# A change to a kernel

A Trainium2 kernel in raw Bass. Each change is traced through the code before it is run; then its result is given, and at the end why.

## The inputs

From the reference program:

~~~python
D_MODEL = 1024
BATCH = 1
SEQ = 512
DEPTH = 1
ATT_HEADS = 8
ATT_HEAD_DIM = 64
IDX_HEADS = 8
IDX_HEAD_DIM = 64
TOPK_MAX = 256
Q_BLOCK = 128
RET_HEADS = 4
RET_HEAD_DIM = 128
RET_CHUNK = 128
ROPE_THETA = 10000.0
ATT_WIDTH = ATT_HEADS * ATT_HEAD_DIM
RET_WIDTH = RET_HEADS * RET_HEAD_DIM
MIX_WIDTH = ATT_WIDTH + RET_WIDTH
IN_SPLITS = (ATT_WIDTH, ATT_WIDTH, ATT_WIDTH, IDX_HEADS * IDX_HEAD_DIM, IDX_HEAD_DIM, IDX_HEADS,
             RET_WIDTH, RET_WIDTH, RET_WIDTH, RET_WIDTH)
IN_WIDTH = sum(IN_SPLITS)
N_GROUPS = 4
EXPERTS_PER_GROUP = 8
N_EXPERTS = N_GROUPS * EXPERTS_PER_GROUP
EXPERT_TOPK = 2
D_EXPERT = 256
N_MOD = 6
EPS = 1e-6
kernel_name = 'hybrid_dsa_retention_hmoe_block'
_drawn_inputs = setup_inputs
def setup_inputs(seed: int = 0) -> dict:
    key = jax.random.key(seed)
    ks = jax.random.split(key, 20)
    f32 = jnp.float32
    nrm = lambda k, shape, s: jax.random.normal(k, shape, f32) * s
    L = DEPTH
    x = jax.random.normal(ks[0], (BATCH, SEQ, D_MODEL), f32)
    c = jax.random.normal(ks[1], (BATCH, D_MODEL), f32)
    positions = (jax.random.randint(ks[2], (BATCH, 1), 0, 1024) + jnp.arange(SEQ)[None, :]).astype(jnp.int32)
    return {
        'x': x,
        'c': c,
        'positions': positions,
        'g_pre_mix': 1.0 + nrm(ks[3], (L, D_MODEL), 0.05),
        'w_ada': nrm(ks[4], (L, D_MODEL, N_MOD * D_MODEL), 0.5 * D_MODEL ** -0.5),
        'b_ada': nrm(ks[5], (L, N_MOD * D_MODEL), 0.02),
        'w_in': nrm(ks[6], (L, D_MODEL, IN_WIDTH), D_MODEL ** -0.5),
        'w_out': nrm(ks[7], (L, MIX_WIDTH, D_MODEL), MIX_WIDTH ** -0.5),
        'g_post_mix': 1.0 + nrm(ks[8], (L, D_MODEL), 0.05),
        'g_pre_ffn': 1.0 + nrm(ks[9], (L, D_MODEL), 0.05),
        'w_group': nrm(ks[10], (L, D_MODEL, N_GROUPS), D_MODEL ** -0.5),
        'b_group': nrm(ks[11], (L, N_GROUPS), 0.01),
        'w_expert': nrm(ks[12], (L, D_MODEL, N_EXPERTS), D_MODEL ** -0.5),
        'b_expert': nrm(ks[13], (L, N_EXPERTS), 0.01),
        'w_gate_exp': nrm(ks[14], (L, N_EXPERTS, D_MODEL, D_EXPERT), D_MODEL ** -0.5),
        'w_up_exp': nrm(ks[15], (L, N_EXPERTS, D_MODEL, D_EXPERT), D_MODEL ** -0.5),
        'w_down_exp': nrm(ks[16], (L, N_EXPERTS, D_EXPERT, D_MODEL), D_EXPERT ** -0.5),
        'g_post_ffn': 1.0 + nrm(ks[17], (L, D_MODEL), 0.05),
    }
def setup_inputs(seed=0):
    import zlib
    import numpy as np
    out = dict(_drawn_inputs(seed))
    spreads = {}
    factors = {'b_group': 3.057, 'b_expert': 2.802, 'g_post_ffn': 3.832}
    for name, (base, spread) in spreads.items():
        noise = np.random.default_rng([zlib.crc32(name.encode()), seed]).standard_normal(out[name].shape)
        drawn = base * np.exp(spread * noise) if base else spread * noise
        out[name] = __import__('jax').numpy.asarray(drawn.astype(out[name].dtype))
    for name, factor in factors.items():
        out[name] = (out[name] * factor).astype(out[name].dtype)
    return out
~~~

## The kernel

This version passes the check below. Parts that the changes do not touch are left out, as marked.

~~~python
from contextlib import ExitStack
import math
import numpy as np
import concourse.bass as bass
from concourse import mybir
P = 128
D = 1024
S = 512
NB = S // P
KD = D // P
HEADS, DH = 8, 64
RHEADS, RDH = 4, 128
# ... lines 13 to 22 left out
MAGIC = 1.5 * 2.0 ** 23
TWO_PI = (6.28125, 0.0019350051879882812, 3.019916050268e-07)
HALF = P // 2
# ... lines 26 to 47 left out
GU_LANDED = {p: sum(64 if q in SOON else 32 for q in ORDER[:POS[p] + 1] if GU_SLOT[q] == GU_SLOT[p]) for p in ORDER}
# ... lines 49 to 52 left out
NOBODY = 8 * S
# ... lines 54 to 64 left out
I32 = mybir.dt.int32
U32 = mybir.dt.uint32
COL = {"qa": 0, "ka": 512, "va": 1024, "qi": 1536, "kw": 2048, "qr": 2120, "kr": 2632, "vr": 3144, "gr": 3656}
KW = DH + HEADS
KINDS = ["qi", "kw", "ka", "qa", "va", "qr", "kr", "vr", "gr"]
TURNED = ("qi", "kw", "ka", "qa", "qr", "kr")
def last_block(kind):
    return 0 if kind == "kw" else NB - 1
PROJECTED = [(kind, b) for kind in KINDS for b in range(last_block(kind) + 1)]
ITEMS = ([("ada", 0), ("ada", 1), ("ada", 2), ("ada", 3), ("in", "qi"), ("in", "kw"), ("ada", 4), ("in", "ka"),
          ("ada", 5), ("in", "qa"), ("ada", 6), ("in", "va"), ("ada", 7), ("in", "qr"), ("ada", 8), ("in", "kr"),
# ... lines 76 to 78 left out
ADA_BESIDE = {kind: 4 + i for i, kind in enumerate(k for k in KINDS if k != "kw")}
C_ID, C_CAUSAL, C_LT, C_ONES, C_TRIG, C_IOTA = 0, 128, 256, 384, 512, 516
# ... lines 81 to 85 left out
C_ZERO = C_EPS + 1
NCONST = C_ZERO + 1
def shape_constants():
    c = np.zeros((P, NCONST), np.float32)
    i = np.arange(P)
    c[:, C_ID:C_ID + P] = np.eye(P)
    c[:, C_CAUSAL:C_CAUSAL + P] = np.where(i[None, :] <= i[:, None], 0.0, NEG)
    c[:, C_LT:C_LT + P] = i[:, None] < i[None, :]
# ... lines 94 to 100 stand in the diff
    part, far, a, s = i // HALF, i // 32 % 2, i // 4 % 8, i % 4
    c[:, C_ROW:C_ROW + P] = 2 * (32 * far + 8 * s + a) + part + 1
    c[:, C_EPS] = EPS
    g = 1.0 - 2.0 ** (-5.0 - np.arange(RHEADS))
    diff = np.arange(S)[None, None, :] - i[:, None, None]
    decay = np.where(diff >= 0, np.exp(np.log(g)[None, :, None] * np.maximum(diff, 0)), 0.0) * RDH ** -0.5
    pair = (np.arange(NB)[None, :, None] * P + i[:, None, None]) * 2 + np.arange(2)[None, None, :]
    c[:, C_PAIR:C_PAIR + 2 * NB] = pair.reshape(P, 2 * NB) - NOBODY
    e = np.arange(NE)
    c[:, C_KEY:C_KEY + NE] = NE - 1 - e + np.where(e < FIXED, 2.0 * NE * S * (FIXED - e), 0.0)
    return c, decay.reshape(P, RHEADS * S).astype(np.float32)
IHEADS = [(b, h) for b in range(1, NB) for h in range(HEADS)]
AHEADS = [(b, h) for b in range(NB) for h in range(HEADS)]
class Plan:
    def __init__(self):
        self.bank, self.before, last = {}, {}, {}
        self.tp, self.sc, self.rope, self.unit, self.scores = {}, {}, {}, {}, 0
        self.v = {}
        def use(name, bank, width=1):
            self.bank[name] = bank
            self.before[name] = [last[b] for b in range(bank, bank + width) if b in last]
            for b in range(bank, bank + width):
# ... lines 123 to 139 left out
        idx_from, att_from, ret_from = units.index(("ka", 1)), units.index(("va", 0)), units.index(("gr", 0))
        for n, (s, b) in enumerate(units):
            name = ("unit", s, b)
            if (s, b) == ("ka", 0):
                use(("kwback",), 7)
            self.unit[name] = n
            use(name, n % 2)
            step(*name)
            if s in TURNED:
                self.rope[name] = len(self.rope)
# ... lines 150 to 178 left out
            if s in ("ka", "va", "kr") and b == NB - 1:
                m = {"ka": 2, "va": 3, "kr": 4}[s]
# ... lines 181 to 199 left out
        use(("table",), 7)
# ... lines 201 to 208 left out
def build(nc, t, out):
    plan = Plan()
    steps = plan.steps
    with ExitStack() as ctx:
        def sb(name, words, dt=F32, parts=P):
            return ctx.enter_context(nc.sbuf_tensor(name, [parts, words], dt))
        def sem(name):
            return ctx.enter_context(nc.semaphore(name))
        psum = ctx.enter_context(nc.psum_tensor("psum", [P, 8 * 512], F32))
        ps = [psum[:, i * 512:(i + 1) * 512] for i in range(8)]
        ring = sb("ring", RING * SLOT)
        xs = sb("xs", NB * D)
        hT = sb("hT", KD * S)
        work = sb("work", 4 * 2048 + 512)
        both_bufs = sb("both_bufs", 2048 + 2560)
        ropebuf, retbuf = both_bufs[:, 0:2048], both_bufs[:, 2048:4608]
        rows = sb("rows", 4 * D)
        accB, G1, S2, T2 = (rows[:, i * D:(i + 1) * D] for i in range(4))
        score = sb("score", P * (2 + 3 + 4))
        cst = sb("cst", NCONST)
# ... lines 229 to 234 left out
        ctl = sb("ctl", NOV + 1 + NE, I32)
        gix = sb("gix", 1, U32)
        six = sb("six", 1, U32)
        x3 = xs[:, :].rearrange("p (b d) -> p b d", b=NB)
        hT3 = hT[:, :].rearrange("p (k t) -> p k t", k=KD)
        ident = cst[:, C_ID:C_ID + P]
        ones = cst[:, C_ONES:C_ONES + P]
        qaT = work[:, 0:2048].rearrange("p (c t) -> p c t", c=4)
        kaT = work[:, 2048:4096].rearrange("p (c t) -> p c t", c=4)
        va = work[:, 4096:6144].rearrange("p (b e) -> p b e", b=NB)
        qiT = work[:, 6144:8192].rearrange("p (c t) -> p c t", c=4)
# ... lines 246 to 256 stand in the diff
        mixA = work[:, 6144:8192].rearrange("p (c t) -> p c t", c=4)
        Rsb = work[:, 0:2048].rearrange("p (b e) -> p b e", b=NB)
        def tail(s):
# ... lines 260 to 264 left out
        into.update(qr=qrT, kr=krT)
# ... lines 266 to 268 left out
        def gate_and_up(s):
            if s < RING:
                return ring[:, s * SLOT:s * SLOT + 2 * KD * F]
            return (rows[:, :], both_bufs[:, 0:2 * KD * F], xs[:, 0:2 * KD * F])[s - RING]
# ... lines 273 to 277 left out
        def cols(at, n):
            return sm[:, at:at + n]
# ... lines 280 to 304 left out
        x_ss, x_r, x_n = sem("x_ss"), sem("x_r"), sem("x_n")
        wout_done = sem("wout_done")
# ... lines 307 to 314 stand in the diff
        relu_ready, relu_used = sem("relu_ready"), sem("relu_used")
        mod_done, mod_ready = sem("mod_done"), sem("mod_ready")
        it_ready, kw_out = sem("it_ready"), sem("kw_out")
# ... lines 318 to 359 left out
        h2_dram = nc.dram_tensor("h2_rows", [S, D], F32, kind="Internal").ap()
        st_dram = nc.dram_tensor("norm_rows", [2, D], F32, kind="Internal").ap()
        y_dram = nc.dram_tensor("pair_rows", [2 * S, D], F32, kind="Internal").ap()
# ... lines 363 to 376 left out
        def bank(use):
            return ps[plan.bank[use]]
        def read_out(use):
# ... lines 380 to 384 left out
            if use == ("kwback",):
                return rope_ab, plan.rope[("unit", "ka", 0)] + 1
            if use in plan.rope:
                return rope_ab, plan.rope[use] + 1
            if use in plan.v:
                return v_ready, plan.v[use] + 1
            if kind == "unit":
# ... lines 392 to 400 left out
                    "rank": lambda: (early_ready, 1),
                    "wout": lambda: (mix_n, use[1] + 1)}[kind]()
        def take(pe, use):
            for earlier in plan.before[use]:
                pe.wait_ge(*read_out(earlier))
            return ps[plan.bank[use]]
        def used_up(item):
            kind, what = item
            if kind == "ada":
                return ada_done, what + 1
            if kind == "in":
                return unit_done, plan.unit[("unit", what, last_block(what))] + 1
            return wout_done, NB
        def rotated(kind):
            return roped, plan.rope[("unit", kind, last_block(kind))] + 1
# ... lines 416 to 423 stand in the diff
            return evac, plan.tp[use] + 1 - KD
        XG = [work[:, (4 + i) * D:(5 + i) * D] for i in range(GATHERS)]
        XT = [hT[:, (2 + i) * KD * P:(3 + i) * KD * P].rearrange("p (k c) -> p k c", k=KD) for i in range(2)]
# ... lines 427 to 431 left out
        YG = [room[:, i * 2 * D:(i + 1) * 2 * D].rearrange("p (j d) -> p j d", j=2)
              for room in (rows, both_bufs) for i in range(2)]
        BLANK = score[:, 0:D]
        SEL = [score[:, i * S:(i + 1) * S] for i in range(DIRECT)]
        SUM_BANK, SUMMED = (2, 4, 0, 6), 2
# ... lines 437 to 443 left out
        def load_half(sp, e, s, part, signal):
            w = KD * F // 2
            at = gate_and_up(s)
            for m, weights in enumerate((wg_d, wu_d)):
                sp.dma_start(at[:, (2 * m + part) * w:(2 * m + part + 1) * w],
                             pick(weights, e)[:, part * w:(part + 1) * w]).then_inc(signal, 16)
        def load_down(sp, e, s, signal):
            sp.dma_start(down_rows(s), pick(wd_d, e)).then_inc(signal, 16)
        def load_down_half(sp, e, s, part, signal):
            c = slice(part * D, (part + 1) * D)
# ... lines 454 to 459 left out
        def iT(h, j):
            at = (0, 512, 896, 1152)[j] + (h % 2) * 1280
            return retbuf[:, at:at + S - j * P]
        zero = cst[:, C_ZERO:C_ZERO + 1]
        eps = cst[:, C_EPS:C_EPS + 1]
# ... lines 465 to 472 left out
        SMX = [xs[:, i * 512:(i + 1) * 512] for i in range(2)]
        PEX = [xs[:, 1024 + i * 512:1536 + i * 512] for i in range(2)]
# ... lines 475 to 485 left out
        def rt(at, n):
            return score[:, at:at + NB * n].rearrange("p (b n) -> p b n", b=NB)
        def spare(at, n):
            return retbuf[:, 2048 + at:2048 + at + n]
        LG, GMAX, GSUBV, GEXV, GSUM, GTOP = rt(0, 36), rt(144, 1), rt(152, NG), rt(168, NG), rt(184, 1), rt(188, 1)
# ... lines 491 to 512 left out
        RANK_AT, EARLY_AT = (spare(at, NB * NEARLY).rearrange("p (b n) -> p b n", b=NB) for at in (320, 336))
# ... lines 514 to 518 left out
        def _(sp):
            sp.dma_start(cst[:, :], t["cst"]).then_inc(cst_in, 16)
            for n, (kind, what) in enumerate(ITEMS):
# ... lines 522 to 530 left out
                elif kind == "in":
                    width = KW if what == "kw" else 512
                    sp.dma_start(chunk(n, width), w_in[:, :, COL[what]:COL[what] + width]).then_inc(landed[s], 16)
                else:
                    sp.dma_start(chunk(n), w_out[:, :, what * 512:(what + 1) * 512]).then_inc(landed[s], 16)
# ... lines 536 to 542 stand in the diff
            sp.dma_start(w_router[:, :, NG:NG + NE], w_exp).then_inc(router_in, 16)
            for e in (0, 3):
                sp.wait_ge(*used_up(LAST_IN[e]))
# ... lines 546 to 556 left out
            sp.wait_ge(unit_done, len(plan.unit))
# ... lines 558 to 590 left out
            for part in range(2):
                sp.wait_ge(gu_mm if part else gu_half, 1)
                for place in SOON:
                    load_half(sp, name(place), GU_SLOT[place], part, gu_in[GU_SLOT[place]])
# ... lines 595 to 601 left out
            for part in range(2):
                for place in UNITS[HALVED]:
                    s = GU_SLOT[place]
                    sp.wait_ge(gu_mm, GU_FREED[place])
                    load_half(sp, name(place), s, part, gu_rest[0] if part else gu_in[s])
            for part in range(2):
# ... lines 608 to 619 left out
            rows = y_dram.rearrange("(b p j) d -> b p j d", b=NB, j=2)
            for b in range(NB):
                sp.dma_start(YG[b], rows[b]).then_inc(y_back[b], 16)
            sp.wait_ge(gu_mm, NS)
            sp.dma_start(x3[:, NB - 1, :], out_blocks[NB - 1]).then_inc(x_in, 16)
            for part, c in enumerate(HALVES):
                sp.wait_ge(o_add, part + 1)
# ... lines 627 to 632 left out
        def _(pe):
            def chunk_unit(name, b):
# ... lines 635 to 639 left out
                at = tokens(name)
# ... lines 641 to 653 left out
                mm.then_inc(unit_done, 1)
            def turn_weights_back():
                o = take(pe, ("kwback",))
                pe.wait_ge(kw_out, 1)
# ... lines 658 to 661 left out
            def sum_mod(i):
                m, half = i // 2, i % 2
# ... lines 664 to 684 left out
            for b in range(NB):
                if b == NB - 2:
                    sum_mod(RING - 1)
                pe.wait_ge(x_n, b + 1)
# ... lines 689 to 702 left out
            def idx(b, h):
# ... lines 704 to 706 left out
                pe.wait_ge(*rotated("kw"))
                pe.matmul(o[:, 0:n], qiT[lo:lo + DH, h // 2, b * P:(b + 1) * P], kiT[lo:lo + DH, 0:n],
                          start=True, stop=True).then_inc(sc_done, 1)
            def ret_scores(h):
                if h == 0:
                    pe.wait_ge(*rotated("kr"))
# ... lines 713 to 877 left out
            def gate_up(u):
# ... lines 879 to 885 left out
                for k in range(KD):
# ... lines 887 to 893 left out
                    for h, place in enumerate(UNITS[u]):
                        rows = slice(h * n, (h + 1) * n)
# ... lines 896 to 906 left out
            def end_last(u):
# ... lines 908 to 912 left out
                def down_half(i):
# ... lines 914 to 919 left out
                    for n in range(2):
                        o = ps[Y_BANK[(2 * u + n) % 3]]
                        for h, place in enumerate(UNITS[u]):
                            rows = slice(h * r, (h + 1) * r)
# ... lines 924 to 936 left out
            def down(u):
# ... lines 938 to 941 left out
                for n in range(2):
# ... lines 943 to 946 left out
                    for i in range(KF):
                        for h, place in enumerate(UNITS[u]):
                            rows = slice(h * r, (h + 1) * r)
# ... lines 950 to 962 left out
            def overflow(o):
                pe.wait_ge(ov_x, o * 16 + 16)
                rows = XG[0].rearrange("p (q k) -> p k q", k=KD)
                for k in range(KD):
                    mm = pe.transpose(ps[2 + k // 4][:, (k % 4) * P:(k % 4 + 1) * P], rows[:, k, :], ident)
# ... lines 968 to 1016 left out
        def _(act):
            a = nc.scalar
            act.dma_start(cc, t["c"].rearrange("a (p k) -> (a p) k", k=KD)).then_inc(c_in, 16)
            act.dma_start(posi, prow(t["positions"], S)).then_inc(pos_in, 16)
            act.dma_start(cg, pcol("g_pre_mix")).then_inc(pre_in, 16)
            act.dma_start(cb.rearrange("p (m k) -> p m k", m=2),
# ... lines 1023 to 1029 stand in the diff
            for b in range(NB):
                a.activation(xn[:, b, :], x3[:, b, :], ACT.Square, accum_out=ss1[:, b:b + 1]).then_inc(x_ss, 1)
            act.wait_ge(x_ss, NB)
            a.activation(r1, ss1, ACT.Sqrt, bias=eps, scale=1.0 / D).then_inc(rooted, 1)
            act.wait_ge(x_r, 1)
            for b in range(NB):
                a.activation(xn[:, b, :], x3[:, b, :], ACT.Identity, bias=zero, scale=ss1[:, b:b + 1]).then_inc(x_n, 1)
            def bring(use, dst):
                act.wait_ge(tp_done, plan.tp[use] + 1)
                n = dst.shape[1] if len(dst.shape) == 2 else dst.shape[1] * dst.shape[2]
                src = bank(use)[:, 0:n]
                if len(dst.shape) == 3:
                    src = src.rearrange("p (c t) -> p c t", c=dst.shape[1])
                a.activation(dst, src, ACT.Copy).then_inc(evac, 1)
            act.wait_ge(gs_ready, 2)
            for k in range(0, KD, 2):
# ... lines 1046 to 1056 stand in the diff
            act.dma_start(rb[:, NG:NG + NE], prow(t["b_expert"], NE)).then_inc(post_in, 16)
# ... lines 1058 to 1083 stand in the diff
                    act.wait_ge(sc_done, plan.sc[s] + 1)
                    if i >= 2:
                        act.wait_ge(relu_used, i - 1)
                    a.activation(RELU[i % 2][:, 0:n], bank(s)[:, 0:n], ACT.Relu).then_inc(relu_ready, 1)
                elif s[0] == "att":
# ... lines 1089 to 1094 left out
                    a.activation(PEX[u % 2][:, 0:n], SMX[u % 2][:, 0:n], ACT.Exp, bias=nmx[:, u % 2:u % 2 + 1],
                                 scale=-1.0, accum_out=rsum[:, b, h:h + 1]).then_inc(att_exp, 1)
                elif s[0] == "pt":
# ... lines 1098 to 1101 left out
                elif s[0] == "even":
                    for u in (s[1], s[1] + 1):
                        n = (AHEADS[u][0] + 1) * P
                        act.wait_ge(att_inv, u // 2 + 1)
                        a.activation(PEX[u % 2][:, 0:n], PEX[u % 2][:, 0:n], ACT.Identity, bias=zero,
                                     scale=rinv[:, u % 2:u % 2 + 1]).then_inc(att_even, 1)
                elif s[0] == "pv" and AHEADS[s[1]][1] == HEADS - 2:
                    b = AHEADS[s[1]][0]
                    act.wait_ge(o_done, s[1] + 2)
                    a.activation(mixA[:, :, b * P:(b + 1) * P],
                                 bank(("atto", b))[:, :].rearrange("p (c t) -> p c t", c=4), ACT.Copy).then_inc(att_ready, 1)
                elif s[0] == "reto":
# ... lines 1114 to 1118 left out
                    a.activation(Rsb[:, :, h * RDH:(h + 1) * RDH],
                                 bank(s)[:, :].rearrange("p (b e) -> p b e", b=NB), ACT.Copy).then_inc(R_ready, 1)
                elif s[0] == "RETN":
                    act.wait_ge(unit_done, len(plan.unit))
                    act.wait_ge(ret_ss, RHEADS)
                    a.activation(rr, ssr, ACT.Sqrt, bias=eps, scale=1.0 / RDH).then_inc(ret_sq, 1)
                    for b in range(NB):
                        bring(("rett", b), hT3[:, 4:8, b * P:(b + 1) * P])
                elif s[0] == "OUT":
                    for b in range(NB + 1):
                        if b < NB:
                            w = plan.bank[("wout", b)] * 512
# ... lines 1131 to 1133 left out
                            a.activation(rm[:, b:b + 1], ssm[:, b:b + 1], ACT.Sqrt, bias=eps,
                                         scale=1.0 / D).then_inc(rooted, 1)
# ... lines 1136 to 1140 left out
                        if b < NB:
# ... lines 1142 to 1144 left out
                            a.activation(r2[:, b:b + 1], ss2[:, b:b + 1], ACT.Sqrt, bias=eps,
                                         scale=1.0 / D).then_inc(res_sq, 1)
# ... lines 1147 to 1150 left out
            def turned(u):
                if u >= 2:
                    act.wait_ge(gu_mm, u - 1)
                for q in range(2):
                    act.wait_ge(xt_mm, 2 * u + 1 + q)
                    a.activation(XT[u % 2][:, 4 * q:4 * q + 4, :],
                                 ps[XT_BANK[q]][:, :].rearrange("p (k c) -> p k c", k=4), ACT.Copy).then_inc(xt_ev, 1)
            def gated(u):
# ... lines 1159 to 1161 left out
                a.activation(EG[u % 2], ps[GU_BANK[u % 2]][:, 0:F], ACT.Exp, scale=-1.0).then_inc(gu_exp, 1)
            def hid_turned(u):
# ... lines 1164 to 1166 left out
                a.activation(HT[u % 2].rearrange("p i c -> p (i c)"), ps[HT_BANK][:, 0:KF * P],
                             ACT.Copy).then_inc(ht_ev, 1)
            def downed(u):
# ... lines 1170 to 1174 left out
                a.activation(YO[u % 2][:, 0:512], ps[Y_BANK[(2 * u) % 3]][:, :], ACT.Identity, bias=zero,
                             scale=row_wt[:, u:u + 1]).then_inc(y_evA, 1)
# ... lines 1177 to 1180 left out
            def overflow(o):
                act.wait_ge(ov_turned, o + 1)
                for q in range(2):
                    ins = a.activation(XT[0][:, 4 * q:4 * q + 4, :],
                                       ps[2 + q][:, :].rearrange("p (k c) -> p k c", k=4), ACT.Copy)
                ins.then_inc(ov_brought, 1)
                act.wait_ge(ov_gu, o + 1)
                a.activation(EG[1], ps[4][:, 0:F], ACT.Exp, scale=-1.0).then_inc(ov_exp, 1)
                act.wait_ge(ov_ht, o + 1)
                a.activation(HT[0].rearrange("p i c -> p (i c)"), ps[HT_BANK][:, 0:KF * P], ACT.Copy).then_inc(ov_htev, 1)
                act.wait_ge(ov_y, o + 1)
                act.wait_ge(ov_ix, o * 3 + 3)
                a.activation(YO[0][:, 0:512], ps[6][:, :], ACT.Identity, bias=zero, scale=over_wt).then_inc(ov_evA, 1)
# ... lines 1194 to 1206 left out
            for i in range(KF):
                act.wait_ge(ht_mm, NU + i)
                a.activation(HT[(NU - 1) % 2][:, i, :], ps[HT_BANK][:, i * P:(i + 1) * P], ACT.Copy).then_inc(ht_ev, 1)
            downed(NU - 1)
            a.activation(yr, eps.to_broadcast([P, NB]), ACT.Sqrt, bias=eps).then_inc(root_set, 1)
            act.wait_ge(root_set, 2)
            for b in range(NB):
# ... lines 1214 to 1216 left out
                a.activation(yr[:, b:b + 1], yss[:, b:b + 1], ACT.Sqrt, bias=eps, scale=1.0 / D).then_inc(y_sq, 1)
                if b == NB - 2:
                    act.wait_ge(y_inv, b + 1)
                    a.activation(YG[b][:, 1, :], YG[b][:, 1, :], ACT.Identity, bias=zero,
                                 scale=yss[:, b:b + 1]).then_inc(y_scaled, 1)
        @block.vector
        def _(dve):
            v = nc.vector
            chained = [0]
            def link(ins):
                chained[0] += 1
                ins.then_inc(v_chain, 1)
                dve.wait_ge(v_chain, chained[0])
            def relay(ins, s, n):
                ins.then_inc(s, 1)
# ... lines 1232 to 1238 left out
            def ada(i, piece, pieces):
                m, half = i // 2, i % 2
                acc = (accA[:, m, :] if m < 2 else accB)[:, half * 512:(half + 1) * 512]
                w = chunk(AT[("ada", i)])
                if m < 2:
                    if pieces == 4 and piece == 0:
                        dve.wait_ge(quarter_in, 16)
                    else:
                        dve.wait_ge((half_in, landed)[2 * piece // pieces][AT[("ada", i)]], 16)
                elif piece == 0:
                    land(dve, AT[("ada", i)])
                if piece == 0:
                    if m >= 2 and half == 0:
                        dve.wait_ge(bias_in, 16 * (m - 1))
                for k in range(piece * KD // pieces, (piece + 1) * KD // pieces):
                    if m < 2 and k == 0:
                        ins = v.tensor_scalar(acc, w[:, 0, :], sc_[:, 0:1], None, ALU.mult)
                    else:
                        ins = v.scalar_tensor_tensor(out=acc, in0=w[:, k, :], scalar=sc_[:, k:k + 1], in1=acc,
                                                     op0=ALU.mult, op1=ALU.add)
                    if k < KD - 1:
# ... lines 1260 to 1278 stand in the diff
                    if (i, piece) == (RING - 1, 2):
                        dve.wait_ge(rooted, 1)
                        v.reciprocal(ss1, r1).then_inc(x_r, 1)
                    ada(i, piece, pieces)
            dve.wait_ge(pre_in, 32)
            dve.wait_ge(modA_done, 2)
            o = bank(("modA",))
            v.tensor_tensor(sh1, o[:, 0:KD], cb[:, 0:KD], ALU.add).then_inc(gs_ready, 1)
            link(v.tensor_tensor(modA_s[:, 0:KD], o[:, KD:2 * KD], cb[:, KD:2 * KD], ALU.add))
            relay(v.scalar_tensor_tensor(out=gs1, in0=modA_s[:, 0:KD], scalar=1.0, in1=cg, op0=ALU.add,
                                         op1=ALU.mult), gs_ready, 2)
            for k in range(1, KD, 2):
# ... lines 1291 to 1318 stand in the diff
            def topk():
                for b in range(1, NB):
# ... lines 1321 to 1344 left out
            def logits(b):
                dve.wait_ge(router_done, b + 1)
                o = bank(("router", b))
                if b == 0:
                    link(v.tensor_tensor(rb[:, :], o[:, 36:72], rb[:, :], ALU.add))
                ins = v.scalar_tensor_tensor(out=LG[:, b, :], in0=o[:, 0:36], scalar=ss2[:, b:b + 1],
                                             in1=rb[:, :], op0=ALU.mult, op1=ALU.add)
                relay(ins, lg_ready, b + 1)
            def routing():
                def numbers(n):
                    return cst[:, C_IOTA:C_IOTA + n].unsqueeze(1).to_broadcast([P, NB, n])
# ... lines 1356 to 1361 left out
                v.tensor_tensor(GSUBV, LG[:, :, 0:NG], GMAX.to_broadcast([P, NB, NG]), ALU.subtract).then_inc(g_sub, 1)
# ... lines 1363 to 1377 left out
                v.tensor_tensor(DSUB, BEST[:, :, 1:2], BEST[:, :, 0:1], ALU.subtract).then_inc(d_sub, 1)
                link(v.tensor_tensor(OH1, ET, EM.to_broadcast([P, NB, NE]), ALU.is_equal))
                dve.wait_ge(oh_ready, 1)
                link(v.tensor_tensor(OH2, OH, OH1, ALU.subtract))
                dve.wait_ge(rank_done, 1)
                link(v.tensor_copy(score[:, 960:1120], bank(("rank",))[:, 0:(NB + 1) * NE]))
# ... lines 1384 to 1417 left out
                for n in range(2):
                    c = slice(n * 512, (n + 1) * 512)
                    v.tensor_tensor(G2[:, c], bank(("MOD", 5, n))[:, :], G2[:, c], ALU.mult).then_inc(mod_ready, 1)
# ... lines 1421 to 1483 left out
                def iota(n):
                    return cst[:, C_IOTA:C_IOTA + n].unsqueeze(1).to_broadcast([P, 2 * NB, n])
                link(v.tensor_tensor(IN_TILE, in_pairs(TILE, NT), iota(NT), ALU.is_equal))
                v.tensor_tensor(IN_ROW, in_pairs(ROW, P),
                                cst[:, C_ROW:C_ROW + P].unsqueeze(1).to_broadcast([P, 2 * NB, P]), ALU.is_equal)
                v.tensor_tensor(IN_WT, IN_TILE, in_pairs(wts, NT), ALU.mult)
                v.tensor_tensor(IN_TILE, IN_TILE, cst[:, C_PAIR:C_PAIR + 2 * NB].unsqueeze(2).to_broadcast(
                    [P, 2 * NB, NT]), ALU.mult).then_inc(slot_ready, 1)
                link(v.tensor_tensor(OVC, BINC.unsqueeze(1).to_broadcast([P, NOV, NE]),
                                cst[:, C_IOTA:C_IOTA + NOV].unsqueeze(2).to_broadcast([P, NOV, NE]), ALU.is_le))
# ... lines 1494 to 1498 left out
                v.tensor_copy(row_wt, bank(("table",))[:, NT:2 * NT]).then_inc(wt_ready, 1)
                link(v.tensor_scalar(pid_t[:, FIRST_UNITS:NT], bank(("table",))[:, FIRST_UNITS:NT], float(NOBODY), None,
# ... lines 1501 to 1504 left out
            for s in steps:
                if s in plan.rope:
                    rotate(s)
                elif s in plan.v:
                    pass
                elif s[0] == "unit":
                    pass
                elif s[0] == "gate":
# ... lines 1513 to 1516 left out
                    relay(v.tensor_tensor(gr[:, b, :], bank(("unit", "gr", b))[:, :], gr[:, b, :], ALU.mult), g_ready,
                          b + 1)
                elif s[0] == "idx":
# ... lines 1520 to 1529 left out
                    if h == HEADS - 1:
                        link(v.tensor_tensor(m[:, b * P:n], m[:, b * P:n], cst[:, C_CAUSAL:C_CAUSAL + P], ALU.add))
                elif s[0] == "att":
# ... lines 1533 to 1536 left out
                    if u == 0:
                        dve.wait_ge(x_n, NB)
                    if u >= 2:
                        dve.wait_ge(att_exp, u - 1)
                    v.tensor_tensor_reduce(SMX[u % 2][:, 0:n], bank(s)[:, 0:n], mask_of(b),
                                           -ATT_SCALE, 3.0e38, ALU.add, ALU.min,
                                           nmx[:, u % 2:u % 2 + 1]).then_inc(att_max, 1)
                elif s[0] == "even":
                    b, h = AHEADS[s[1]]
                    dve.wait_ge(att_exp, s[1] + 2)
                    if s[1] >= 2:
                        dve.wait_ge(att_even, s[1])
# ... lines 1549 to 1555 stand in the diff
                elif s[0] == "ret":
                    h = s[1]
                    if h == 0:
# ... lines 1559 to 1563 left out
                    for j in range(NB):
                        n = S - j * P
                        dve.wait_ge(sc_done, plan.sc[("ret", h, j)] + 1)
                        v.tensor_tensor(iT(h, j), bank(("ret", h, j))[:, 0:n], decay[:, h, 0:n],
                                        ALU.mult).then_inc(it_ready, 1)
                elif s[0] == "reto":
                    h = s[1]
                    if h == 0:
                        dve.wait_ge(roped, len(plan.rope))
                    dve.wait_ge(R_ready, h + 1)
                    R = Rsb[:, :, h * RDH:(h + 1) * RDH]
                    sq = ropebuf[:, 0:NB * RDH].rearrange("p (b e) -> p b e", b=NB)
                    link(v.tensor_tensor(sq, R, R, ALU.mult))
                    relay(v.tensor_reduce(ssr[:, h * NB:(h + 1) * NB], sq, AX, ALU.add), ret_ss, h + 1)
                    if h == 2:
                        for g in range(3):
                            Rg = Rsb[:, 0:NB - 1, g * RDH:(g + 1) * RDH]
                            ins = v.tensor_tensor(Rg, Rg, gr[:, 0:NB - 1, g * RDH:(g + 1) * RDH], ALU.mult)
                        link(ins)
                    elif h == 3:
# ... lines 1584 to 1586 left out
                elif s[0] == "RETN":
# ... lines 1588 to 1594 left out
                elif s[0] == "MOD":
# ... lines 1596 to 1601 left out
                    for n in range(2):
                        c = slice(n * 512, (n + 1) * 512)
                        o = bank(("MOD", m, n))
                        if m == 2:
                            ins = v.tensor_tensor(G1[:, c], o, G1[:, c], ALU.mult)
                        elif m == 3:
                            ins = v.tensor_copy(T2[:, c], o)
                        elif m == 4:
                            ins = v.scalar_tensor_tensor(out=S2[:, c], in0=o, scalar=1.0, in1=S2[:, c], op0=ALU.add,
                                                         op1=ALU.mult)
                        ins.then_inc(mod_ready, 1)
                elif s[0] == "OUT":
                    shift_router()
                    for b in range(NB):
                        w = plan.bank[("wout", b)] * 512
# ... lines 1617 to 1635 left out
                        v.tensor_tensor(H2[b % 2], H2[b % 2], T2, ALU.add).then_inc(h2_ready, 1)
# ... lines 1637 to 1669 left out
            def select():
                dve.wait_ge(blank_out, 16 * DIRECT)
                link(v.tensor_copy(tok_f, tok_t[:, NS:NU]))
                for i in range(DIRECT):
                    for b in range(NB):
                        ins = v.tensor_scalar(SEL[i][:, b * P:(b + 1) * P], cst[:, C_IOTA:C_IOTA + P], float(b * P),
                                              tok_f[:, i:i + 1], ALU.add, ALU.is_equal)
                ins.then_inc(sel_ready, 1)
# ... lines 1678 to 1705 left out
            def combine(b):
                y = YG[b]
                dve.wait_ge(sel_done, b + 1)
                at = SUM_BANK[b] * 512
                relay(v.tensor_tensor(y[:, 0, :], y[:, 0, :], psum[:, at:at + D], ALU.add), y_sum, b + 1)
# ... lines 1711 to 1716 left out
            def scale(b):
# ... lines 1718 to 1725 left out
            scale(0)
# ... lines 1727 to 1729 left out
            scale(1)
# ... lines 1731 to 1740 left out
        def _(pool):
            g = nc.gpsimd
            def rotate(s):
# ... lines 1744 to 1752 stand in the diff
            g.memset(accB, 0.0).then_inc(accB_clear, 1)
            bias(2)
            for s in steps:
                if s in plan.rope:
                    rotate(s)
                if s[0] == "MOD" and s[1] < 5:
                    bias(s[1] + 1)
            pool.wait_ge(mod_ready, 6)
            pool.dma_start(st_dram[0:1, :], S2[0:1, :]).then_inc(st_out, 16)
            pool.dma_start(st_dram[1:2, :], T2[0:1, :]).then_inc(st_out, 16)
# ... lines 1763 to 1770 left out
            token_bound, pair_bound = g.to_reg(S - 1), g.to_reg(2 * S - 1)
# ... lines 1772 to 1832 left out
def kernel(**inputs):
# ... lines 1834 to 1836 left out
    cst, decay = shape_constants()
    given = {name: np.ascontiguousarray(inputs[name]) for name in INPUTS}
    given.update(cst=cst, decay=decay)
# ... lines 1840 to 1847 left out
~~~

## The check

Each version is built for the chip and then run in the instruction-level simulator with its race detector on. The run must end, and the outputs must be finite and agree with the reference within bounds. A version can fail by a data race, a semaphore race, a deadlock, NaN or inf, wrong values, a read of memory that it has not written, or a refusal by the build. The simulator fills memory that was never written with NaN and refuses most reads of bytes that still belong to an earlier tile.

## Change 1, to the kernel above

~~~diff
--- before.py
+++ after.py
@@ -94,7 +94,7 @@
     c[:, C_ONES:C_ONES + P] = 1.0
     for n, half in enumerate((DH // 2, RDH // 2)):
         c[:, C_TRIG + 2 * n] = np.float32(10000.0) ** (-(i % half).astype(np.float32) / np.float32(half))
-        c[:, C_TRIG + 2 * n + 1] = np.where(i // half % 2 == 0, 1.0, -1.0)
+        c[:, C_TRIG + 2 * n + 1] = np.where(i // half % 2 == 0, -1.0, 1.0)
     c[:, C_IOTA:C_IOTA + P + 1] = np.arange(P + 1)
     p = np.arange(NEARLY)
     c[:, C_FIX:C_FIX + NEARLY] = P * (p // 2) + p % 2 + 1
@@ -246,11 +246,10 @@
         kiT = work[:, 8192:8704]
         head_wts = retbuf[DH:KW, 0:S]
         into = {"qi": qiT, "ka": kaT, "qa": qaT}
-        trig = xs[:, 2048:4096].rearrange("p (n f t) -> p n f t", n=2, f=2)
-        posi = ropebuf[:, 0:S].bitcast(I32)
-        posf, turns = xs[:, 0:S], xs[:, S:2 * S]
-        CROSS = [ropebuf[:, i * S:(i + 1) * S] for i in range(2)]
+        trig = [home.rearrange("p (f t) -> p f t", f=2) for home in (ropebuf[:, 0:2 * S], xs[:, 2048:2048 + 2 * S])]
         SWAPPED = [ropebuf[:, (2 + i) * S:(3 + i) * S] for i in range(2)]
+        posi = SWAPPED[0].bitcast(I32)
+        posf, turns = T2[:, 0:S], T2[:, S:2 * S]
         decay = xs[:, 2048:4096].rearrange("p (h t) -> p h t", h=RHEADS)
         xn = work[:, 0:4096].rearrange("p (b d) -> p b d", b=NB)
         accA = work[:, 4096:6144].rearrange("p (m n) -> p m n", m=2)
@@ -307,8 +306,8 @@
         ang_ready, trig_ready = sem("ang_ready"), sem("trig_ready")
         modA_done, gs_ready = sem("modA_done"), sem("gs_ready")
         unit_done, tp_done, sc_done, o_done = sem("unit_done"), sem("tp_done"), sem("sc_done"), sem("o_done")
-        rope_ab, roped, swapped, pos_in = (sem("rope_ab"), sem("roped"), [sem("swapped0"), sem("swapped1")],
-                                                       sem("pos_in"))
+        rope_ab, roped, swapped, crossed, pos_in = (sem("rope_ab"), sem("roped"), sem("swapped"), sem("crossed"),
+                                                    sem("pos_in"))
         evac = sem("evac")
         v_ready = sem("v_ready")
         g_exp, g_ready = sem("g_exp"), sem("g_ready")
@@ -416,8 +415,6 @@
         def pieces(kind):
             half = (RDH if kind in ("qr", "kr") else DH) // 2
             return [slice(at, at + half) for at in range(0, P, half)]
-        def swaps_to(r):
-            return sum(16 * len(pieces(u[1])) for u, n in plan.rope.items() if n <= r and n % 2 == r % 2)
         def tokens(kind):
             return slice(P if kind == "qi" else 0, S)
         def brought(use):
@@ -536,7 +533,7 @@
                 if (kind, what) == ("ada", 2):
                     sp.dma_start(x3, t["x"].rearrange("a (b p) d -> (a p) b d", p=P)).then_inc(x_in, 16)
                 if (kind, what) == ("in", "gr"):
-                    sp.wait_ge(rope_ab, len(plan.rope))
+                    sp.wait_ge(roped, len(plan.rope))
                     sp.dma_start(xs[:, 2048:4096], t["decay"]).then_inc(decay_in, 16)
             sp.wait_ge(sc_done, plan.sc[("idx",) + IHEADS[-1]] + 1)
             sp.dma_start(w_router[:, :, 0:NG], w_grp).then_inc(router_in, 16)
@@ -1023,7 +1020,13 @@
                           b_ada[0:2, :].rearrange("m (p k) -> p m k", k=KD)).then_inc(pre_in, 16)
             act.wait_ge(c_in, 16)
             a.activation(ctmp[:, 0:8], cc, ACT.Exp, scale=-1.0).then_inc(c_exp, 1)
+            def sines(n):
+                act.wait_ge(ang_ready, n + 1)
+                a.activation(trig[n][:, 1, :], trig[n][:, 1, :], ACT.Sin, bias=zero,
+                             scale=cst[:, C_TRIG + 2 * n + 1:C_TRIG + 2 * n + 2]).then_inc(trig_ready, 1)
+                a.activation(trig[n][:, 0, :], trig[n][:, 0, :], ACT.Sin).then_inc(trig_ready, 1)
             act.wait_ge(cst_in, 16)
+            sines(0)
             a.activation(r1, eps.to_broadcast([P, NB]), ACT.Sqrt, bias=eps).then_inc(root_set, 1)
             act.wait_ge(root_set, 1)
             act.wait_ge(x_in, 16)
@@ -1046,11 +1049,6 @@
                 act.wait_ge(tp_done, k + 1)
                 a.activation(hT3[:, k, :], bank(("x", k))[:, :], ACT.Identity, bias=sh1[:, k:k + 1],
                              scale=gs1[:, k:k + 1]).then_inc(x_evA, 1)
-            for n in range(2):
-                act.wait_ge(ang_ready, n + 1)
-                a.activation(trig[:, n, 1, :], trig[:, n, 1, :], ACT.Sin, bias=zero,
-                             scale=cst[:, C_TRIG + 2 * n + 1:C_TRIG + 2 * n + 2]).then_inc(trig_ready, 1)
-                a.activation(trig[:, n, 0, :], trig[:, n, 0, :], ACT.Sin).then_inc(trig_ready, 1)
             act.dma_start(G1, prow(t["g_post_mix"], D)).then_inc(post_in, 16)
             act.dma_start(S2, prow(t["g_pre_ffn"], D)).then_inc(post_in, 16)
             act.dma_start(rb[:, 0:NG], prow(t["b_group"], NG)).then_inc(post_in, 16)
@@ -1058,26 +1056,28 @@
             def swap(s):
                 kind = s[1]
                 r, at = plan.rope[s], tokens(kind)
-                act.wait_ge(rope_ab, r + 1)
+                act.wait_ge(unit_done, plan.unit[s] + 1)
+                if kind == "kw":
+                    a.activation(head_wts, bank(s)[DH:KW, :], ACT.Copy).then_inc(kw_out, 1)
                 if r >= 2:
                     act.wait_ge(roped, r - 1)
                 rows = pieces(kind)
                 for n, here in enumerate(rows):
                     there = rows[(n ^ 1) % 2] if kind == "kw" else rows[n ^ 1]
-                    act.dma_start(SWAPPED[r % 2][here, at], CROSS[r % 2][there, at]).then_inc(swapped[r % 2], 16)
+                    ins = a.activation(SWAPPED[r % 2][here, at], bank(s)[there, at], ACT.Copy)
+                ins.then_inc(swapped, 1)
             for s in steps:
                 if s in plan.v:
                     name, b = s[1:]
                     act.wait_ge(unit_done, plan.unit[s] + 1)
                     a.activation((vr if name == "vr" else va)[:, b, :], bank(s)[:, :], ACT.Copy).then_inc(v_ready, 1)
-                elif s == ("unit", "kw", 0):
-                    act.wait_ge(unit_done, plan.unit[s] + 1)
-                    a.activation(head_wts, bank(s)[DH:KW, :], ACT.Copy).then_inc(kw_out, 1)
+                elif s in plan.rope:
+                    swap(s)
                 elif s[0] == "unit" and s[1] == "gr":
                     act.wait_ge(unit_done, plan.unit[s] + 1)
                     a.activation(gr[:, s[2], :], bank(s)[:, :], ACT.Exp, scale=-1.0).then_inc(g_exp, 1)
-                elif s[0] == "sums" and s[1] in TURNED:
-                    swap(("unit",) + s[1:])
+                elif s == ("sums", "ka", 0):
+                    sines(1)
                 elif s[0] == "idx":
                     b, h = s[1:]
                     i, n = IHEADS.index((b, h)), (b + 1) * P
@@ -1260,19 +1260,19 @@
                         link(ins)
                 if piece == pieces - 1:
                     ins.then_inc(ada_done, 1)
-            def angles():
-                dve.wait_ge(pos_in, 16)
-                link(v.tensor_copy(posf, posi))
-                for n in range(2):
-                    cos, sin = trig[:, n, 0, :], trig[:, n, 1, :]
-                    link(v.tensor_scalar(sin, posf, cst[:, C_TRIG + 2 * n:C_TRIG + 2 * n + 1], None, ALU.mult))
-                    link(v.tensor_scalar(turns, sin, 1.0 / (2 * math.pi), MAGIC, ALU.mult, ALU.add))
-                    link(v.tensor_scalar(turns, turns, MAGIC, None, ALU.subtract))
-                    for part in TWO_PI:
-                        link(v.scalar_tensor_tensor(out=sin, in0=turns, scalar=-part, in1=sin, op0=ALU.mult, op1=ALU.add))
-                    link(v.tensor_scalar(sin, sin, 3.1415925, -3.1415925, ALU.min, ALU.max))
-                    link(v.scalar_tensor_tensor(out=cos, in0=sin, scalar=-1.0, in1=sin, op0=ALU.mult, op1=ALU.min))
-                    v.tensor_scalar(cos, cos, math.pi / 2, None, ALU.add).then_inc(ang_ready, 1)
+            def angles(n):
+                cos, sin = trig[n][:, 0, :], trig[n][:, 1, :]
+                link(v.tensor_scalar(sin, posf, cst[:, C_TRIG + 2 * n:C_TRIG + 2 * n + 1], None, ALU.mult))
+                link(v.tensor_scalar(turns, sin, 1.0 / (2 * math.pi), MAGIC, ALU.mult, ALU.add))
+                link(v.tensor_scalar(turns, turns, MAGIC, None, ALU.subtract))
+                for part in TWO_PI:
+                    link(v.scalar_tensor_tensor(out=sin, in0=turns, scalar=-part, in1=sin, op0=ALU.mult, op1=ALU.add))
+                link(v.tensor_scalar(sin, sin, 3.1415925, -3.1415925, ALU.min, ALU.max))
+                link(v.scalar_tensor_tensor(out=cos, in0=sin, scalar=-1.0, in1=sin, op0=ALU.mult, op1=ALU.min))
+                v.tensor_scalar(cos, cos, math.pi / 2, None, ALU.add).then_inc(ang_ready, 1)
+            dve.wait_ge(pos_in, 16)
+            link(v.tensor_copy(posf, posi))
+            angles(0)
             for i in range(RING):
                 pieces = 4 if i == RING - 1 else 2
                 for piece in range(pieces):
@@ -1291,28 +1291,23 @@
                 dve.wait_ge(tp_done, k + 1)
                 v.tensor_scalar(hT3[:, k, :], bank(("x", k))[:, :], gs1[:, k:k + 1], sh1[:, k:k + 1], ALU.mult,
                                 ALU.add).then_inc(x_evV, 1)
-            angles()
             def rotate(s):
                 kind, g = s[1:]
                 r, at = plan.rope[s], tokens(kind)
                 table = 1 if kind in ("qr", "kr") else 0
                 rows = slice(0, DH if kind == "kw" else P)
                 dst = kiT if kind == "kw" else into[kind][:, g, :]
-                dve.wait_ge(unit_done, plan.unit[s] + 1)
+                dve.wait_ge(swapped, r + 1)
                 dve.wait_ge(trig_ready, 2 * table + 2)
-                if r >= 2:
-                    dve.wait_ge(roped, r - 1)
-                if kind == "kw":
-                    dve.wait_ge(kw_out, 1)
                 if (kind, g) == ("ka", 0):
                     dve.wait_ge(kw_turned, 1)
                     back = bank(("kwback",))[:, 0:NB * HEADS].rearrange("p (b h) -> p b h", b=NB)
                     link(v.tensor_scalar(wi, back, IDX_SCALE, None, ALU.mult))
                 o = bank(s)[rows, at]
-                v.tensor_tensor(dst[rows, at], o, trig[rows, table, 0, at], ALU.mult)
+                ins = v.tensor_tensor(dst[rows, at], o, trig[table][rows, 0, at], ALU.mult)
                 if kind == "kw":
-                    v.tensor_tensor(dst[DH:2 * DH, :], o, trig[rows, table, 0, :], ALU.mult)
-                v.tensor_tensor(CROSS[r % 2][rows, at], o, trig[rows, table, 1, at], ALU.mult).then_inc(rope_ab, 1)
+                    ins = v.tensor_tensor(dst[DH:2 * DH, :], o, trig[table][rows, 0, :], ALU.mult)
+                ins.then_inc(rope_ab, 1)
             def mask_of(b):
                 at = (None, 0, 256, 640)[b]
                 return cst[:, C_CAUSAL:C_CAUSAL + P] if b == 0 else score[:, at:at + (b + 1) * P]
@@ -1549,7 +1544,10 @@
                     v.reciprocal(rinv, rsum[:, b, h:h + 2]).then_inc(att_inv, 1)
                 elif s[0] == "sums":
                     kind, b = s[1:]
-                    if kind != "kw" and b < NB - 1:
+                    if kind == "kw":
+                        dve.wait_ge(x_n, NB)
+                        angles(1)
+                    elif b < NB - 1:
                         ada(ADA_BESIDE[kind], b, NB - 1)
                 elif s[0] == "keys":
                     select_keys({"qa": 4, "va": 4, "qr": 2, "kr": 2}.get(s[1], 0))
@@ -1744,9 +1742,14 @@
                 kind, b = s[1:]
                 r, at = plan.rope[s], tokens(kind)
                 dst = (kiT if kind == "kw" else into[kind][:, b, :])[:, at]
+                other = SWAPPED[r % 2][:, at]
+                table = 1 if kind in ("qr", "kr") else 0
+                pool.wait_ge(trig_ready, 2 * table + 2)
+                pool.wait_ge(swapped, r + 1)
+                g.tensor_tensor(other, other, trig[table][:, 1, at], ALU.mult).then_inc(crossed, 1)
+                pool.wait_ge(crossed, r + 1)
                 pool.wait_ge(rope_ab, r + 1)
-                pool.wait_ge(swapped[r % 2], swaps_to(r))
-                g.tensor_tensor(dst, dst, SWAPPED[r % 2][:, at], ALU.add).then_inc(roped, 1)
+                g.tensor_tensor(dst, dst, other, ALU.add).then_inc(roped, 1)
             def bias(m):
                 pool.wait_ge(accB_clear, m - 1)
                 pool.dma_start(accB[0:1, :], b_ada[m:m + 1, :]).then_inc(bias_in, 16)
~~~

### Trace

1. The hunks in order.
 - Constants: the sine sign column flips, so the first half of each pair gets -1.
 - Buffers: `trig` becomes two homes, `ropebuf[:, 0:1024]` and `xs[:, 2048:3072]`. `posi` moves to `SWAPPED[0]`, words 1024 to 1535 of `ropebuf`. `posf` and `turns` move to `T2`, and `CROSS` goes.
 - Semaphores: `swapped` becomes one semaphore, `crossed` is new, and `swaps_to` goes.
 - SP: the decay load waits on `roped` instead of `rope_ab`.
 - ACT: `sines(0)` runs early and `sines(1)` at `("sums","ka",0)`. `swap` copies straight from PSUM by activation.
 - DVE: `angles(0)` runs before the ada loop and `angles(1)` at the kw sums step. `rotate` loses its cross product.
 - Pool: `rotate` multiplies the swapped rows by sine, then adds.

2. Is the sign right? Before, the product was made at the source row and then moved, so source half 0 carried +1 into half 1. Now the multiply is at the destination. For half = 32, row 0 gets x[0]cos - x[32]sin and row 32 gets x[32]cos + x[0]sin. For half = 64, rows 0 and 64 behave alike. Same rotation, and frequencies use `i % half`, equal in both halves.

3. kw pieces: `there = rows[(n ^ 1) % 2]` gives n=0→32:64, n=1→0:32, n=2→32:64, n=3→0:32. Only bank rows 0 to 63 are read, and SWAPPED is filled on all 128 rows. Rows 64 to 95 have sign -1 since 64//32 is 2, which suits a copy of row 32 upward. DVE fills `kiT` rows 0:64 and 64:128, so Pool's 128-row add reads written bytes. For qi both sides use tokens 128:512.

4. Operand legality. ACT reads PSUM at partition 32 and writes SBUF at 0, with 32-row pieces at 0/32/64/96 and 64-row pieces at 0/64. ScalarE may read PSUM. Pool's operands `other`, `trig` and `dst` are all SBUF, so the PSUM ban on GpSimd is kept. DVE has one PSUM input and one SBUF input.

5. Can ACT and DVE collide in the unit's bank? The Trainium skill's PSUM page says two engines on one bank and quadrant collide, even read against read. ACT's last piece posts `swapped`, and DVE has `dve.wait_ge(swapped, r + 1)` before reading `o`. ACT is strict FIFO, so the single increment covers the earlier pieces and the kw head-weight copy. That replaces the removed `kw_out` wait. PE reuses the bank after `rope_ab, plan.rope[use] + 1`, posted by DVE after ACT's reads.

6. SWAPPED reuse, first trips. r=0 and r=1 use slots 0 and 1 with no wait. r=2 has `act.wait_ge(roped, 1)`: Pool finished r=0, including the read of `other`. A middle trip, r=7, waits for 6, which covers r=5 in slot 1; the last trip follows the same formula. Pool's in-place multiply posts `crossed`, and `pool.wait_ge(crossed, r + 1)` precedes the add, so cross-core staleness does not arise. `dst` is covered by `rope_ab`.

7. Does `posi` in SWAPPED[0] survive its read? `posf` is copied under `link`, then `angles(0)` posts `ang_ready` 1. ACT passes `sines(0)` on that value before any swap, so swap 0 follows the read.

8. `trig[1]` over x block 2: `angles(1)` has `dve.wait_ge(x_n, NB)`, and ACT's four Identity reads of x3 are then done. The squares were finished at `x_ss` NB. At the other end, decay waits for all `roped`. Every Pool multiply and, through `rope_ab`, every DVE cosine read is then complete. `sq` in `ropebuf` also waits for all `roped`, closing `trig[0]`.

9. `T2` between the two angle passes: accB, G1 and S2 occupy other quarters of `rows`. The printed writer `v.tensor_copy(T2[:, c], o)` is at MOD 3, on DVE after linked `turns` and `posf` reads. Other users of T2 or ropebuf in omitted lines cannot be judged.

10. Deadlock? `sines(0)` waits for DVE's `angles(0)`, which needs `pos_in`, issued on ACT's queue beforehand. DVE's angle pass needs no other ACT result. ACT's swap needs `unit_done` and older `roped`; DVE's rotate needs that swap; Pool needs both. Each wait points to the same or an earlier step. For `sines(1)`, `ang_ready` 2 comes from DVE's kw sums step. The kw unit precedes ka in KINDS, though the step placement lines are omitted. The first use of table 1 is qr, after `("sums","ka",0)`. The old code already had kw and ka sums steps, since it swapped at them.

11. Semaphore values: `trig_ready` has only ACT increments, 2 after `sines(0)` and 4 after `sines(1)`. `swapped`, `rope_ab`, `crossed` and `roped` each have one incrementing engine.

12. Who orders the constants before `angles(0)`? It reads `cst[:, C_TRIG...]`, written by SP's load under `cst_in`. The moved code prints only `dve.wait_ge(pos_in, 16)`. Before, the pass came after `tp_done` and other waits. ACT's `cst_in` wait follows `c_exp`, so `c_exp` does not carry it. The DVE setup lines 1232 to 1238 are left out and stand ahead of this point; a `cst_in` wait may or may not be among them. If absent, DVE would race with the constant load. This stays open.

13. In `angles`, every dependent operation is linked. The final cosine write posts `ang_ready`, and ACT waits for it before overwriting sine and cosine. ACT's sign scale is read after its own `cst_in` wait.

14. Weighing: the rotation algebra, bank hand-offs, slot reuse and order of steps all close. The riskiest new access with printed closure is ACT and DVE both reading the unit bank, closed by `dve.wait_ge(swapped, r + 1)`. The one residue is the early DVE read of `cst`, whose deciding setup lines are omitted; it would be a data race. No printed line proves a fault, so a pass is forecast with moderate confidence.

Verdict before the run: it passes the check (chance of passing: 66 in 100).

### Result

The version passed the check. It also gave the right result on a Trainium2 chip.

## Why change 1 passed

A near version failed with a data race:

~~~text
PsumBankConflict: PSUM bank conflict (core 0): DVE READ(psum) and the earlier Activation READ(psum) both use PSUM bank 0, partitions 0-31, and nothing orders them: the earlier instruction is Activation instruction #27 and engine DVE is only synchronized with Activation instructions through #21.
Prior Instruction I-2825 : ACT Activation out=[dt.float32@both_bufs_set+148608:[[4608, 32], [1, 384]]] in=[dt.float32@psum_set+128:[[4096, 32], [1, 384]], 0, 1, 0] func=ActivationFunctionType.Copy 
[cut]
~~~

From that version to this one:

~~~diff
--- before.py
+++ after.py
@@ -403,6 +403,4 @@
             for earlier in plan.before[use]:
                 pe.wait_ge(*read_out(earlier))
-                if earlier in plan.rope:
-                    pe.wait_ge(swapped, plan.rope[earlier] + 1)
             return ps[plan.bank[use]]
         def used_up(item):
@@ -1300,5 +1298,5 @@
                 rows = slice(0, DH if kind == "kw" else P)
                 dst = kiT if kind == "kw" else into[kind][:, g, :]
-                dve.wait_ge(unit_done, plan.unit[s] + 1)
+                dve.wait_ge(swapped, r + 1)
                 dve.wait_ge(trig_ready, 2 * table + 2)
                 if (kind, g) == ("ka", 0):
~~~

The riskiest spot is the unit's PSUM bank. ACT now reads it in `swap` and DVE reads it in `rotate`, and both become possible at `unit_done`. The passing version holds them apart with `dve.wait_ge(swapped, r + 1)`. ACT posts `swapped` on the last piece of its FIFO queue, so every ACT read of that bank precedes DVE's.

The near version had `dve.wait_ge(unit_done, plan.unit[s] + 1)` in that place. Its message reports a DVE read and an ACT read in bank 0, partitions 0-31, with DVE synchronized with Activation only through #21 while the read is #27. The ACT operands decode as a qi swap: input column 128, 384 columns. The output offset 148608 is 32 × 4608 + 1152, that is partition 32, word 1152, which is `SWAPPED[0]` at token 128. The DVE read is likely the cosine product on `o`.

The rule is the PSUM page's: two engines on one bank and quadrant collide, reads against reads included. The message applies it.

The near version's extra `swapped` wait in `take` protected only PE's reuse of the bank. It can go, because `rope_ab` is posted by DVE after its `swapped` wait and so implies ACT's reads are done.

The trace in hindsight. The forecast was right, and step 5 decided it: it named the ACT and DVE reads, the wait that orders them, and the route through `rope_ab` to PE. Step 10 is false where it says "DVE's angle pass needs no other ACT result": `angles(1)` follows `dve.wait_ge(x_n, NB)`, and ACT posts `x_n`; step 8 quotes that wait itself. No cycle results, since those four ACT increments precede its steps loop. Steps 9, 10 and 12 leaned on left-out lines. The clean detector run settles that no race was found on the early `cst` read of step 12 or on `T2` and `ropebuf` in step 9, and the ended run settles the step placement of step 10; which left-out line orders `cst` stays unseen.

To carry over. When a DMA or cross-product hand-off is replaced by a second engine reading the same PSUM bank, check that the two readers are ordered with each other, not only each with the matmul, and that the bank's release to PE implies both.
